# A change to a kernel

A Trainium2 kernel in Tile for eight cores. Each change is traced through the code before it is run; then its result is given, and at the end why.

## The inputs

From the reference program:

~~~python
D_MODEL = 1024
BATCH = 1
SEQ = 1024
DEPTH = 1
MIX_WIDTH = D_MODEL
RET_WIDTH = MIX_WIDTH // 2
RET_HEADS = 4
RET_HEAD_DIM = RET_WIDTH // RET_HEADS
SB_WIDTH = MIX_WIDTH - RET_WIDTH
SB_HEADS = 8
SB_HEAD_DIM = SB_WIDTH // SB_HEADS
IN_PROJ_WIDTH = 4 * RET_WIDTH + 3 * SB_WIDTH
RET_CHUNK = 128
SB_BLOCK = 128
ROPE_BASE = 10000.0
N_EXPERTS = 32
TOP_K = 4
D_FF = D_MODEL
SWIGLU_LIMIT = 7.0
SWIGLU_ALPHA = 1.702
MOE_BLOCK = 128
EPS = 1e-6
kernel_name = "hymba_retention_stickbreaking_moe"
_drawn_inputs = setup_float32
def setup_float32(seed: int = 0) -> dict:
    key = jax.random.key(0)
    ks = jax.random.split(key, 16)
    f32 = jnp.float32
    nrm = lambda k, shape, scale: jax.random.normal(k, shape, f32) * scale
    return {
        "x": nrm(ks[0], (BATCH, SEQ, D_MODEL), 1.0),
        "attn_norm_g": 1.0 + nrm(ks[1], (DEPTH, D_MODEL), 0.02),
        "w_in": nrm(ks[2], (DEPTH, D_MODEL, IN_PROJ_WIDTH), D_MODEL ** -0.5),
        "ret_norm_g": 1.0 + nrm(ks[3], (DEPTH, RET_HEADS, RET_HEAD_DIM), 0.02),
        "sb_q_norm_g": 1.0 + nrm(ks[4], (DEPTH, SB_HEAD_DIM), 0.02),
        "sb_k_norm_g": 1.0 + nrm(ks[5], (DEPTH, SB_HEAD_DIM), 0.02),
        "w_out": nrm(ks[6], (DEPTH, MIX_WIDTH, D_MODEL), MIX_WIDTH ** -0.5),
        "ffn_norm_g": 1.0 + nrm(ks[7], (DEPTH, D_MODEL), 0.02),
        "w_router": nrm(ks[8], (DEPTH, D_MODEL, N_EXPERTS), D_MODEL ** -0.5),
        "b_router": nrm(ks[9], (DEPTH, N_EXPERTS), 0.01),
        "w_gate_up": nrm(ks[10], (DEPTH, N_EXPERTS, D_MODEL, 2 * D_FF), D_MODEL ** -0.5),
        "b_gate_up": nrm(ks[11], (DEPTH, N_EXPERTS, 2 * D_FF), 0.02),
        "w_down": nrm(ks[12], (DEPTH, N_EXPERTS, D_FF, D_MODEL), D_FF ** -0.5),
        "b_down": nrm(ks[13], (DEPTH, N_EXPERTS, D_MODEL), 0.02),
    }
def setup_float32(seed=0):
    import zlib
    import numpy as np
    out = dict(_drawn_inputs(seed))
    spreads = {}
    factors = {'sb_q_norm_g': 3.553,
     'sb_k_norm_g': 3.606,
     'b_gate_up': 5.857,
     'b_down': 6.631,
     'ret_norm_g': 3.289,
     'b_router': 3.039}
    for name, (base, spread) in spreads.items():
        noise = np.random.default_rng([zlib.crc32(name.encode()), seed]).standard_normal(out[name].shape)
        drawn = base * np.exp(spread * noise) if base else spread * noise
        out[name] = __import__('jax').numpy.asarray(drawn.astype(out[name].dtype))
    for name, factor in factors.items():
        out[name] = (out[name] * factor).astype(out[name].dtype)
    return out
def setup_inputs():
    return {k: jnp.asarray(v).astype(jnp.bfloat16) for k, v in setup_float32(0).items()}
~~~

## The kernel

This version passes the check below. Lines that stand in the diff are not repeated here, as marked.

~~~python
import numpy as np
import concourse.bass as bass
import concourse.tile as tile
from concourse import mybir
F32 = mybir.dt.float32
BF = mybir.dt.bfloat16
I32 = mybir.dt.int32
AF = mybir.ActivationFunctionType
OP = mybir.AluOpType
AX = mybir.AxisListType
GROUPS = [list(range(8))]
EPS = 1e-6
CAP = 192
NB = 8
D = 1024
# ... lines 16 to 21 stand in the diff
    }
def _consts():
    import ml_dtypes
# ... lines 25 to 47 stand in the diff
    tokv[:, :, 1] = np.arange(8)[None, :]
    tokv[:, :, 2] = 1.0
    return dict(cs=cs, intra=intra.astype(np.float32), dec=dec, cb=cb, identf=ident.astype(np.float32),
                iota1=iota1, tokv=tokv.astype(bf),
                padrow=(1024 + np.arange(CAP)).reshape(-1, 1).astype(np.float32))
def kernel(tc, ins, outs):
# ... lines 54 to 149 stand in the diff
                ld(wgu[:, k, :], src[:, k, :])
            wd = wd_p.tile([128, 8, D], BF, name="wd")
            src = ins["w_down"][0][e].rearrange("(k p) c -> p k c", p=128)
            for k in range(0, 8, 2):
# ... lines 154 to 387 stand in the diff
            nc.vector.tensor_copy(tw[:, :, :, 0:3], tokv[:].unsqueeze(1).to_broadcast([128, 4, 8, 3]))
            nc.vector.tensor_copy(tw[:, :, :, 3], wt[:])
            TT(tw[:, :, :, 4], wt[:], tw[:, :, :, 3], OP.subtract)
            MT = ((0, 128), (128, CAP - 128))
            slots = []
            for e in range(4):
                S = mo.tile([128, 8, CAP], BF, name="S")
                for b in range(8):
                    TS(S[:, b, :], iota1[:], pm[:, b, e:e + 1], None, OP.is_equal)
                per = []
                for t, (o, m) in enumerate(MT):
                    pi = ps.tile([128, 5], F32, name="pi")
                    for b in range(8):
                        nc.tensor.matmul(pi[0:m], S[:, b, o:o + m], tw[:, e, b, :], start=b == 0, stop=b == 7)
                    si = m1.tile([128, 5], F32, name=f"si{e}{t}")
                    nc.vector.tensor_copy(si[0:m], pi[0:m])
                    wv = m1.tile([128, 1], F32, name=f"wv{e}{t}")
                    TT(wv[0:m], si[0:m, 3:4], si[0:m, 4:5], OP.add)
                    fi = mo.tile([128, 2], F32, name="fi")
                    STT(fi[0:m, 0:1], si[0:m, 1:2], 128.0, si[0:m, 0:1], OP.mult, OP.add)
                    STT(fi[0:m, 1:2], si[0:m, 2:3], -1.0, padr[0:m, t:t + 1], OP.mult, OP.mult)
                    STT(fi[0:m, 1:2], fi[0:m, 1:2], padr[0:m, t:t + 1], fi[0:m, 0:1], OP.add, OP.add)
                    ig = m1.tile([128, 2], I32, name=f"ig{e}{t}")
                    nc.vector.tensor_copy(ig[0:m], fi[0:m])
                    per.append((o, m, ig, wv))
                slots.append(per)
            for e in range(4):
                wgu, wd = wgus[e], wds[e]
                xgT = mo.tile([128, 8, CAP], BF, name="xgT")
                for (o, m, ig, wv) in slots[e]:
                    xg = mo.tile([128, D], BF, name="xg")
                    nc.gpsimd.indirect_dma_start(xg[0:m], None, xn_all[:, :], bass.IndirectOffsetOnAxis(ap=ig[0:m, 0:1], axis=0))
                    pt = ps.tile([128, 8, 128], BF, name="pt")
                    for k in range(8):
                        nc.tensor.transpose(pt[:, k, 0:m], xg[0:m, k * 128:(k + 1) * 128], ident[0:m, 0:m])
                    nc.vector.tensor_copy(xgT[:, :, o:o + m], pt[:, :, 0:m])
                hT = mo.tile([128, 8, CAP], BF, name="hT")
                for f in range(8):
                    pg = ps.tile([128, 2, CAP], F32, name="pg", bufs=2)
                    wv_ = wgu[:, :, f * 256:(f + 1) * 256].rearrange("p k (c t) -> p k c t", t=2)
                    for t in range(2):
                        for k in range(8):
                            nc.tensor.matmul(pg[:, t, :], wv_[:, k, :, t], xgT[:, k, :], start=k == 0, stop=k == 7)
                    ga = mo.tile([128, CAP], F32, name="ga")
                    TS(ga[:], pg[:, 0, :], bguf[:, e, f, 0:1], 7.0, OP.add, OP.min)
                    up = mo.tile([128, CAP], F32, name="up")
                    TS(up[:], pg[:, 1, :], bguf[:, e, f, 1:2], 7.0, OP.add, OP.min)
                    sgm = mo.tile([128, CAP], F32, name="sgm")
                    ACT(sgm[:], ga[:], AF.Sigmoid, scale=1.702)
                    TS(up[:], up[:], -7.0, 1.0, OP.max, OP.add)
                    TT(ga[:], ga[:], sgm[:], OP.mult)
                    TT(hT[:, f, :], ga[:], up[:], OP.mult)
                for (o, m, ig, wv) in slots[e]:
                    y = mo.tile([128, D], BF, name="y")
                    for n in range(2):
                        s = slice(n * 512, (n + 1) * 512)
                        py = ps.tile([128, 512], F32, name="py", bufs=1)
                        for f in range(8):
                            nc.tensor.matmul(py[0:m], hT[:, f, o:o + m], wd[:, f, s], start=f == 0, stop=f == 7)
                        ACT(y[0:m, s], py[0:m], AF.Copy, scale=wv[0:m])
                    nc.gpsimd.indirect_dma_start(partial[:, :], bass.IndirectOffsetOnAxis(ap=ig[0:m, 1:2], axis=0), y[0:m], None,
                                                 compute_op=OP.add)
            red = m1.tile([128, D], BF, name="red")
            from concourse.kernels.custom_comms.mesh import tile_mesh_reducescatter_device
            tile_mesh_reducescatter_device(tc, red[:], partial[0:1024, :], "R (S p) c -> S p c", replica_groups=GROUPS)
            fin = m1.tile([128, D], BF, name="fin")
            TT(fin[:], resid[:], red[:], OP.add)
            a2a(fin_all[:, :], fin[:], "R p c -> S (R p) c", kind="repeat")
            nc.sync.dma_start(out[0], fin_all[:, :])
~~~

## The check

Each version is built for the chip and then run in the instruction-level simulator with its race detector on. The run must end, and the outputs must be finite and agree with the reference within bounds. A version can fail by a data race, a semaphore race, a deadlock, NaN or inf, wrong values, a read of memory that it has not written, or a refusal by the build. The simulator fills memory that was never written with NaN and refuses most reads of bytes that still belong to an earlier tile. Tile gives a tile its slot at its first write; tiles of one tag take their slots in the order in which the code first writes them, while other ready work may be reordered; a deadlock over slots is found when the kernel is built. The race detector takes semaphore waits and drains, with what follows from them, as order. Queue order serves between TensorE's matmuls and transposes, except in the row-tile case below; on another engine it does not order a compute instruction's write after an earlier compute instruction's read, whatever the distance. It also counts as data races, when nothing orders them, two engines on one PSUM bank and 32-partition quadrant, reads included; two matmuls from different row tiles of one tiling mode into one bank and quadrant; and two Pool instructions in which different Q7 cores both read or both write the same 16 partitions, the cores being counted from each operand's start partition. A wait on an engine's compute instruction covers its earlier compute instructions. Most reads of SBUF or PSUM bytes last written under another tensor's name are refused, padding included.

## Change 1, to the kernel above

~~~diff
--- before.py
+++ after.py
@@ -16,6 +16,7 @@
 def input_shard_spec():
     ax = ("core_a", "core_b", "hbm")
     return {
+        "x": (None, ax, None),
         "w_gate_up": (None, ax, None, None),
         "b_gate_up": (None, ax, None),
         "w_down": (None, ax, None, None),
@@ -25,23 +26,29 @@
     bf = ml_dtypes.bfloat16
     half = 64
     inv = (10000.0 ** (-np.arange(half, dtype=np.float32) / np.float32(half))).astype(np.float32)
-    ang = np.arange(1024, dtype=np.float32)[:, None] * inv[None, :]
-    cs = np.stack([np.cos(ang), np.sin(ang)], 0).astype(np.float32)
-    cs = cs.reshape(2, 8, 128, half).transpose(2, 0, 1, 3).copy()
+    ang = inv[:, None] * np.arange(1024, dtype=np.float32)[None, :]
+    ang = np.concatenate([ang, ang], 0)
+    cs = np.stack([np.cos(ang), np.sin(ang)], 1).astype(np.float32)
     lg = np.log(1.0 - 2.0 ** (-5.0 - np.arange(4, dtype=np.float64)))
     n = np.arange(128)
-    diff = n[None, :] - n[:, None]
-    intra = np.where(diff >= 0, np.exp(lg[:, None, None] * np.maximum(diff, 0)), 0.0) * 128 ** -0.5
+    intra = np.where(n[None, :] >= n[:, None], 1.0, 0.0)[None] * np.exp(-lg[:, None, None] * (n[None, :, None] + 1.0)) * 128 ** -0.5
     dec = np.zeros((4, 128, 4), np.float32)
     dec[:, :, 0] = np.exp(lg[:, None] * (n + 1.0))
     dec[:, :, 1] = np.exp(lg[:, None] * (127.0 - n)) * 128 ** -0.5
     dec[:, :, 2] = np.exp(lg * 128)[:, None]
     k = np.arange(128)
     ident = np.eye(128)
-    row_gt_col = (k[:, None] > k[None, :]).astype(np.float32)
-    row_lt_col = (k[:, None] < k[None, :]).astype(np.float32)
+    nge = -(k[:, None] > k[None, :]).astype(np.float32)
+    rlt = (k[:, None] < k[None, :]).astype(np.float32)
     ones = np.ones((128, 128))
-    cb = np.stack([ident, row_gt_col, row_lt_col, ones], 1).astype(bf)
+    bd = np.zeros((128, 128))
+    bd[:64, :64] = 1
+    bd[64:, 64:] = 1
+    psw = np.zeros((128, 128))
+    psw[k[64:], k[64:] - 64] = -1.0
+    psw[k[:64], k[:64] + 64] = 1.0
+    mneg = np.where(k[:, None] < k[None, :], 0.0, -30000.0)
+    cb = np.stack([ident, nge, rlt, ones, -ones, bd, psw, mneg], 1).astype(bf)
     iota1 = np.tile(np.arange(1, CAP + 1, dtype=np.float32)[None, :], (128, 1)).astype(bf)
     tokv = np.zeros((128, 8, 3), np.float32)
     tokv[:, :, 0] = k[:, None]
@@ -54,96 +61,114 @@
     nc = tc.nc
     out = outs[0]
     C = {k: nc.inline_tensor(v, name="c_" + k) for k, v in _consts().items()}
-    pid = nc.sync.partition_id()
-    hd = nc.sync.snap(pid // 2)
     TT = nc.vector.tensor_tensor
     TS = nc.vector.tensor_scalar
     STT = nc.vector.scalar_tensor_tensor
     ACT = nc.scalar.activation
+    MM = nc.tensor.matmul
+    GT = nc.gpsimd.tensor_tensor
+    PSUM = bass.MemoryType.PSUM
     partial = nc.dram_tensor("partial", [1024 + CAP, D], BF)
     xn_all = nc.dram_tensor("xn_all", [1024, D], BF)
     fin_all = nc.dram_tensor("fin_all", [1024, D], BF)
-    def bcast_rows(ap_1d, p=128):
-        return ap_1d.unsqueeze(0).to_broadcast([p] + list(ap_1d.shape))
+    def a2a(outt, inn, pattern, kind="rearrange"):
+        with tc.collective(replica_groups=GROUPS, shared_outs=[outt], sems=1) as cc:
+            (rv,) = cc.sems
+            inc = cc.remote_dma_broadcast_einops(outt, inn, remote_sem=rv, **{kind: pattern})
+            cc.wait_inc(rv, inc, acquire=[outt])
     from contextlib import ExitStack
     es = ExitStack()
     with es:
+        nc.scalar.preload_act_table_set("natural_log_exp_and_others")
         cst = es.enter_context(tc.tile_pool(name="cst", bufs=1))
         wgu_p = es.enter_context(tc.tile_pool(name="wgu", bufs=2))
         wd_p = es.enter_context(tc.tile_pool(name="wd", bufs=2))
         ld = nc.sync.dma_start
-        cb = cst.tile([128, 4, 128], BF, name="cb")
-        nc.scalar.dma_start(cb[:], C["cb"][:, :, :])
-        ident, rgt, rlt, ones = (cb[:, i, :] for i in range(4))
+        lda = nc.scalar.dma_start
+        ldg = nc.gpsimd.dma_start
         att = ExitStack()
         ap_ = att.enter_context(tc.tile_pool(name="att", bufs=1))
-        xp = att.enter_context(tc.tile_pool(name="xp", bufs=3))
-        xbs = [xp.tile([128, D], BF, name="xb") for _ in range(2)]
+        x_own = cst.tile([128, D], BF, name="x_own")
+        ld(x_own[:], ins["x"][0])
+        g1 = ap_.tile([128, D], BF, name="g1")
+        lda(g1[:], ins["attn_norm_g"][0:1, :].to_broadcast([128, D]))
+        cb = cst.tile([128, 8, 128], BF, name="cb")
+        lda(cb[:], C["cb"][:, :, :])
+        ident, nge, rlt, ones, nones, bd, psw, mneg = (cb[:, i, :] for i in range(8))
+        epst = cst.tile([128, 1], F32, name="epst")
+        nc.vector.memset(epst[:], EPS)
+        pid = nc.sync.partition_id()
+        hd = nc.sync.snap(pid // 2)
         w_sb = ap_.tile([128, NB, 576], BF, name="w_sb")
-        xr = ins["x"][0].rearrange("(b p) d -> p b d", p=128)
         wr = ins["w_in"][0].rearrange("(k p) c -> p k c", p=128)
-        for b in range(2):
-            ld(xbs[b][:], xr[:, b, :])
         o64 = nc.sync.snap(pid * 64)
         o128 = nc.sync.snap(hd * 128)
-        for dst, n, off, base in ((0, 128, o128, 0), (128, 128, o128, 512), (256, 64, o64, 1024),
-                                  (320, 64, o64, 3072), (384, 64, o64, 1536), (448, 64, o64, 2048), (512, 64, o64, 2560)):
+        for dst, n, off, base in ((0, 64, o64, 2048), (64, 64, o64, 2560), (128, 128, o128, 0), (256, 128, o128, 512),
+                                  (384, 64, o64, 1024), (448, 64, o64, 3072), (512, 64, o64, 1536)):
             ld(w_sb[:, :, dst:dst + n], wr[:, :, bass.ds(off + base, n)])
-        for b in range(2, 8):
-            xbs.append(xp.tile([128, D], BF, name="xb"))
-            ld(xbs[b][:], xr[:, b, :])
-        g1 = cst.tile([128, 8], BF, name="g1")
-        nc.scalar.dma_start(g1[:], ins["attn_norm_g"][0].rearrange("(k p) -> p k", p=128), allow_slow_non_contiguous=True)
-        g1f = cst.tile([128, 8], F32, name="g1f")
-        nc.vector.tensor_copy(g1f[:], g1[:])
-        cs = ap_.tile([128, 2, 8, 64], F32, name="cs")
-        nc.scalar.dma_start(cs[:], C["cs"][:, :, :, :])
+        gcol = cst.tile([128, 2], BF, name="gcol")
+        ldg(gcol[0:64, 0:1], ins["sb_q_norm_g"].rearrange("a d -> d a"), allow_slow_non_contiguous=True)
+        ldg(gcol[64:128, 0:1], ins["sb_k_norm_g"].rearrange("a d -> d a"), allow_slow_non_contiguous=True)
+        gcf = cst.tile([128, 1], F32, name="gcf")
+        nc.gpsimd.tensor_scalar(gcf[0:64], gcol[0:64, 0:1], 0.125, None, OP.mult)
+        nc.gpsimd.tensor_copy(gcf[64:128], gcol[64:128, 0:1])
+        cs = ap_.tile([128, 2, 1024], F32, name="cs")
         intra = ap_.tile([128, 128], F32, name="intra")
+        dec = ap_.tile([128, 4], F32, name="dec")
         ld(intra[:], C["intra"][bass.ds(hd, 1), :, :].rearrange("a p f -> (a p) f"))
-        dec = ap_.tile([128, 4], F32, name="dec")
         ld(dec[:], C["dec"][bass.ds(hd, 1), :, :].rearrange("a p f -> (a p) f"))
-        gq = cst.tile([128, 3, 64], BF, name="gq")
-        nc.scalar.dma_start(gq[:, 0, :], ins["sb_q_norm_g"][0:1, :].to_broadcast([128, 64]))
-        nc.scalar.dma_start(gq[:, 1, :], ins["sb_k_norm_g"][0:1, :].to_broadcast([128, 64]))
-        rng = ins["ret_norm_g"].rearrange("a h d -> a (h d)")
-        ld(gq[:, 2, :], rng[:, bass.ds(o64, 64)].to_broadcast([128, 64]))
-        x_own = cst.tile([128, D], BF, name="x_own")
-        ld(x_own[:], ins["x"][0][bass.ds(nc.sync.snap(pid * 128), 128), :])
-        identf = cst.tile([128, 128], F32, name="identf")
-        nc.scalar.dma_start(identf[:], C["identf"][:, :])
-        wo_r = ap_.tile([128, 4, D], BF, name="wo_r")
-        wo_s = ap_.tile([64, 8, D], BF, name="wo_s")
-        nc.scalar.dma_start(wo_r[:], ins["w_out"][0][0:512].rearrange("(k p) d -> p k d", p=128))
-        nc.scalar.dma_start(wo_s[:], ins["w_out"][0][512:1024].rearrange("(k p) d -> p k d", p=64))
-        g2 = ap_.tile([128, D], BF, name="g2")
-        nc.scalar.dma_start(g2[:], ins["ffn_norm_g"][0:1, :].to_broadcast([128, D]))
-        wrt = ap_.tile([128, 8, 32], BF, name="wrt")
-        nc.scalar.dma_start(wrt[:], ins["w_router"][0].rearrange("(k p) e -> p k e", p=128))
-        brt = ap_.tile([1, 32], BF, name="brt")
-        nc.scalar.dma_start(brt[:], ins["b_router"][0:1, :])
-        bdn = ap_.tile([32, D], BF, name="bdn")
-        nc.scalar.dma_start(bdn[:], ins["b_down"][0])
-        bgu = cst.tile([128, 4, 8, 2], BF, name="bgu")
-        for e in range(4):
-            nc.scalar.dma_start(bgu[:, e], ins["b_gate_up"][0][e].rearrange("(f p t) -> p f t", p=128, t=2),
-                                allow_slow_non_contiguous=True)
-        bguf = cst.tile([128, 4, 8, 2], F32, name="bguf")
-        nc.gpsimd.tensor_copy(bguf[:], bgu[:])
-        iota1 = cst.tile([128, CAP], BF, name="iota1")
-        nc.scalar.dma_start(iota1[:], C["iota1"][:, :])
-        tokv = cst.tile([128, 8, 3], BF, name="tokv")
-        nc.scalar.dma_start(tokv[:], C["tokv"][:, :, :])
-        padr = cst.tile([128, 2], F32, name="padr")
-        nc.scalar.dma_start(padr[:, 0:1], C["padrow"][0:128])
-        nc.scalar.dma_start(padr[0:CAP - 128, 1:2], C["padrow"][128:CAP])
-        epst = cst.tile([128, 1], F32, name="epst")
-        nc.vector.memset(epst[:], EPS)
-        zt = cst.tile([128, 512], BF, name="zt")
-        nc.gpsimd.memset(zt[:], 0.0)
-        for i in range((1024 + CAP) // 64):
-            nc.gpsimd.dma_start(partial[i * 64:(i + 1) * 64, :].rearrange("p (h c) -> (p h) c", h=2), zt[:])
+        gr = ap_.tile([128, 64], BF, name="gr")
+        ld(gr[:], ins["ret_norm_g"].rearrange("a h d -> a (h d)")[:, bass.ds(o64, 64)].to_broadcast([128, 64]))
+        xTs = [ap_.tile([128, 512], BF, name=f"xTs{i}") for i in range(2)]
+        xT = [ap_.tile([128, 8, 4, 128], BF, name=f"xT{i}") for i in range(2)]
+        qkT = ap_.tile([128, 1024], BF, name="qkT")
+        kT = ap_.tile([64, 1024], BF, name="kT")
+        wk = att.enter_context(tc.tile_pool(name="wk", bufs=2))
+        ps_ctx = tc.tile_pool(name="ps", bufs=1, space=PSUM)
+        ps = ps_ctx.__enter__()
+        def bank():
+            return ps.tile([128, 512], F32, name="A", bufs=5)
+        junk = ap_.tile([128, D], BF, name="junk")
+        s1 = ap_.tile([128, 1], F32, name="s1")
+        ACT(junk[:], x_own[:], AF.Square, accum_out=s1[:])
+        ACT(s1[:], s1[:], AF.Ln, bias=epst[:], scale=1.0 / D)
+        ACT(s1[:], s1[:], AF.Exp, scale=-0.5)
+        xno = ap_.tile([128, D], BF, name="xno")
+        for i in range(2):
+            s = slice(i * 512, (i + 1) * 512)
+            STT(xno[:, s], x_own[:, s], s1[:], g1[:, s], OP.mult, OP.mult)
+            tp = ps.tile([128, 4, 128], BF, name="A", bufs=5)
+            for k in range(4):
+                nc.tensor.transpose(tp[:, k, :], xno[:, i * 512 + k * 128:i * 512 + (k + 1) * 128], ident)
+            nc.scalar.copy(xTs[i][:], tp[:].rearrange("p k t -> p (k t)"))
+        outs_ = [t[:].rearrange("p r k t -> p r (k t)") for t in xT]
+        with tc.collective(replica_groups=GROUPS, shared_outs=outs_, sems=2) as cc:
+            incs = [cc.remote_dma_broadcast_einops(outs_[i], xTs[i][:], remote_sem=cc.sems[i], repeat="R p f -> S p R f")
+                    for i in range(2)]
+            for i in range(2):
+                cc.wait_inc(cc.sems[i], incs[i], acquire=[outs_[i]])
+        lda(cs[:, 0, :], C["cs"][:, 0, :])
+        lda(cs[:, 1, :], C["cs"][:, 1, :])
+        fm = [bank() for _ in range(5)] + [ps.tile([128, 512], F32, name="po")]
+        for i in range(2):
+            for j in range(6):
+                t, h = divmod(j, 2)
+                for k in range(4):
+                    MM(fm[j][:], w_sb[:, i * 4 + k, t * 128:(t + 1) * 128], xT[i][:, 4 * h:4 * h + 4, k, :],
+                       start=i == 0 and k == 0, stop=i == 1 and k == 3)
+        for h in range(2):
+            s = slice(h * 512, (h + 1) * 512)
+            q2 = wk.tile([128, 512], BF, name="q2")
+            ACT(q2[:], fm[h][:], AF.Square)
+            pst = ps.tile([128, 512], F32, name="B", bufs=2)
+            MM(pst[:], bd, q2[:], start=True, stop=True)
+            rsd = wk.tile([128, 512], F32, name="rsd")
+            ACT(rsd[:], pst[:], AF.Ln, bias=epst[:], scale=1.0 / 64)
+            ACT(rsd[:], rsd[:], AF.Exp, scale=-0.5)
+            STT(qkT[:, s], fm[h][:], gcf[:], rsd[:], OP.mult, OP.mult)
+            ld(kT[:, s], qkT[64:128, s])
         wgus, wds = [], []
-        for e in range(4):
+        def load_expert(e):
             wgu = wgu_p.tile([128, 8, 2048], BF, name="wgu")
             src = ins["w_gate_up"][0][e].rearrange("(k p) c -> p k c", p=128)
             for k in range(8):
@@ -154,234 +179,284 @@
                 ld(wd[:, k:k + 2, :], src[:, k:k + 2, :])
             wgus.append(wgu)
             wds.append(wd)
-        for k in range(8):
-            TS(w_sb[:, k, :], w_sb[:, k, :], g1f[:, k:k + 1], None, OP.mult)
-        gqk = cst.tile([128, 64], F32, name="gqk")
-        STT(gqk[:], gq[:, 0, :], 0.125, gq[:, 1, :], OP.mult, OP.mult)
+        wo = ap_.tile([128, 8, D], BF, name="wo")
+        for k in range(0, 8, 2):
+            ld(wo[:, k:k + 2, :], ins["w_out"][0].rearrange("(k p) d -> p k d", p=128)[:, k:k + 2, :])
+        g2 = ap_.tile([128, D], BF, name="g2")
+        ld(g2[:], ins["ffn_norm_g"][0:1, :].to_broadcast([128, D]))
+        g2c = ap_.tile([128, 8], BF, name="g2c")
+        ld(g2c[:], ins["ffn_norm_g"][0].rearrange("(k p) -> p k", p=128), allow_slow_non_contiguous=True)
+        wrt = ap_.tile([128, 8, 32], BF, name="wrt")
+        ld(wrt[:], ins["w_router"][0].rearrange("(k p) e -> p k e", p=128))
+        brt = ap_.tile([128, 32], BF, name="brt")
+        ld(brt[:], ins["b_router"][0:1, :].to_broadcast([128, 32]))
+        bdn = ap_.tile([32, D], BF, name="bdn")
+        ld(bdn[:], ins["b_down"][0])
+        identf = cst.tile([128, 128], F32, name="identf")
+        ld(identf[:], C["identf"][:, :])
+        iota1 = cst.tile([128, CAP], BF, name="iota1")
+        ld(iota1[:], C["iota1"][:, :])
+        tokv = cst.tile([128, 8, 3], BF, name="tokv")
+        ld(tokv[:], C["tokv"][:, :, :])
+        padr = cst.tile([128, 2], F32, name="padr")
+        ld(padr[:, 0:1], C["padrow"][0:128])
+        ld(padr[0:CAP - 128, 1:2], C["padrow"][128:CAP])
+        bgu = cst.tile([128, 4, 8, 2], BF, name="bgu")
+        for e in range(4):
+            ld(bgu[:, e], ins["b_gate_up"][0][e].rearrange("(f p t) -> p f t", p=128, t=2), allow_slow_non_contiguous=True)
+        load_expert(0)
+        bguf = cst.tile([128, 4, 8, 2], F32, name="bguf")
+        nc.gpsimd.tensor_copy(bguf[:], bgu[:])
+        wrf = ap_.tile([128, 8, 32], F32, name="wrf")
+        GT(wrf[:], wrt[:], g2c[:].unsqueeze(2).to_broadcast([128, 8, 32]), OP.mult)
         ret_send = ap_.tile([128, 8, 66], BF, name="ret_send")
         ret_recv = ap_.tile([128, 8, 66], BF, name="ret_recv")
-        sb_send = ap_.tile([64, 8, 128], BF, name="sb_send")
-        sb_recv = ap_.tile([64, 8, 128], BF, name="sb_recv")
-        sqT = ap_.tile([128, NB, 128], BF, name="sqT")
-        skT = ap_.tile([128, NB, 128], BF, name="skT")
-        slT = ap_.tile([64, NB, 128], BF, name="slT")
-        sv = ap_.tile([128, NB, 64], BF, name="sv")
-        st = ap_.tile([128, 64], F32, name="st")
-        stb = ap_.tile([128, 64], BF, name="stb")
+        sb_send = ap_.tile([128, 8, 64], BF, name="sb_send")
+        sb_recv = ap_.tile([128, 8, 64], BF, name="sb_recv")
+        rT = [ap_.tile([128, 1024], BF, name=f"rT{t}") for t in range(2)]
+        vv = ap_.tile([128, 8, 128], BF, name="vv")
+        rg = ap_.tile([128, 8, 64], F32, name="rg")
+        slg = ap_.tile([128, 8, 64], F32, name="slg")
+        kd = ap_.tile([128, 8, 128], BF, name="kd")
+        sc = ap_.tile([128, 8, 128], BF, name="sc")
+        st = ap_.tile([128, 8, 64], F32, name="st")
+        stb = ap_.tile([128, 8, 64], BF, name="stb")
         rss = ap_.tile([128, 8], F32, name="rss")
-        with tc.tile_pool(name="wk", bufs=2) as wk, tc.tile_pool(name="big", bufs=1) as big, \
-                tc.tile_pool(name="ps", bufs=1, space=bass.MemoryType.PSUM) as ps:
-            for b in range(NB):
-                junk = wk.tile([128, D], BF, name="junk", bufs=1)
-                ssq = wk.tile([128, 1], F32, name="ssq")
-                ACT(junk[:], xbs[b][:], AF.Square, accum_out=ssq[:])
-                rs = wk.tile([128, 1], F32, name="rs")
-                ACT(rs[:], ssq[:], AF.Ln, bias=epst[:], scale=1.0 / D)
-                ACT(rs[:], rs[:], AF.Exp, scale=-0.5)
-                xt_ps = ps.tile([128, 8, 128], BF, name="xt_ps")
+        pr_holder = {}
+        def rot_mul(t, h):
+            s = slice(h * 512, (h + 1) * 512)
+            ab = wk.tile([128, 2, 512], BF, name="ab")
+            for i in range(2):
+                TT(ab[:, i, :], fm[2 + 2 * t + h][:], cs[:, i, s], OP.mult)
+            pr_holder[(t, h)] = ab
+        def rot_mm(t, h):
+            s = slice(h * 512, (h + 1) * 512)
+            ab = pr_holder[(t, h)]
+            pb = ps.tile([128, 512], F32, name="B", bufs=2)
+            MM(pb[:], ident, ab[:, 0, :], start=True, stop=False)
+            MM(pb[:], psw, ab[:, 1, :], start=False, stop=True)
+            nc.scalar.copy(rT[t][:, s], pb[:])
+        def vg(b2):
+            pv = ps.tile([128, 2, 192], F32, name="B", bufs=2)
+            for bb in range(2):
+                b = b2 * 2 + bb
                 for k in range(8):
-                    nc.tensor.transpose(xt_ps[:, k, :], xbs[b][:, k * 128:(k + 1) * 128], ident)
-                xT = wk.tile([128, 8, 128], BF, name="xT")
-                nc.vector.tensor_copy(xT[:], xt_ps[:])
-                pa = ps.tile([128, 256], F32, name="pa")
-                pb = ps.tile([128, 320], F32, name="pb")
-                for k in range(8):
-                    nc.tensor.matmul(pa[:], xT[:, k, :], w_sb[:, k, 0:256], start=k == 0, stop=k == 7)
-                    nc.tensor.matmul(pb[:], xT[:, k, :], w_sb[:, k, 256:576], start=k == 0, stop=k == 7)
-                qk = wk.tile([128, 4, 64], F32, name="qk")
-                ACT(qk[:].rearrange("p a b -> p (a b)"), pa[:], AF.Copy, scale=rs[:])
-                vv = wk.tile([128, 128], BF, name="vv")
-                ACT(vv[:], pb[:, 0:128], AF.Copy, scale=rs[:])
-                sg = wk.tile([128, 192], F32, name="sg")
-                ACT(sg[:], pb[:, 128:320], AF.Copy, scale=rs[:])
-                nc.gpsimd.tensor_copy(sv[:, b, :], vv[:, 64:128])
-                t1 = wk.tile([128, 4, 64], F32, name="t1")
-                t2 = wk.tile([128, 4, 64], F32, name="t2")
-                rqk = wk.tile([128, 2, 2, 64], BF, name="rqk")
-                TT(t1[:], qk[:], cs[:, 0:1, b, :].to_broadcast([128, 4, 64]), OP.mult)
-                nc.gpsimd.tensor_tensor(t2[:], qk[:], cs[:, 1:2, b, :].to_broadcast([128, 4, 64]), OP.mult)
-                t1v = t1[:].rearrange("p (a h) f -> p a h f", h=2)
-                t2v = t2[:].rearrange("p (a h) f -> p a h f", h=2)
-                TT(rqk[:, :, 0, :], t1v[:, :, 0, :], t2v[:, :, 1, :], OP.subtract)
-                TT(rqk[:, :, 1, :], t2v[:, :, 0, :], t1v[:, :, 1, :], OP.add)
-                rq = rqk[:, 0].rearrange("p h f -> p (h f)")
-                rk = rqk[:, 1].rearrange("p h f -> p (h f)")
-                kd = wk.tile([128, 128], BF, name="kd")
-                nc.gpsimd.tensor_scalar(kd[:], rk, dec[:, 1:2], None, OP.mult)
-                sq2 = wk.tile([128, 2, 64], F32, name="sq2")
-                s2 = sg[:, 64:192].rearrange("p (a f) -> p a f", a=2)
-                TT(sq2[:], s2, s2, OP.mult)
-                qs = wk.tile([128, 2], F32, name="qs")
-                nc.vector.tensor_reduce(qs[:], sq2[:], AX.X, OP.add)
-                ACT(qs[:], qs[:], AF.Ln, bias=epst[:], scale=1.0 / 64)
-                ACT(qs[:], qs[:], AF.Exp, scale=-0.5)
-                qn = wk.tile([128, 2, 64], F32, name="qn")
-                STT(qn[:, 0, :], s2[:, 0, :], qs[:, 0:1], gqk[:], OP.mult, OP.mult)
-                TS(qn[:, 1, :], s2[:, 1, :], qs[:, 1:2], None, OP.mult)
-                qc = wk.tile([128, 2, 64], BF, name="qc")
-                kc = wk.tile([128, 3, 64], BF, name="kc")
-                nc.vector.tensor_copy(qc[:, 0, :], qn[:, 0, :])
-                TT(qc[:, 1, :], qn[:, 0, :], qc[:, 0, :], OP.subtract)
-                nc.vector.tensor_copy(kc[:, 0:2, :], qn[:, 1:2, :].to_broadcast([128, 2, 64]))
-                TT(kc[:, 2, :], qn[:, 1, :], kc[:, 0, :], OP.subtract)
-                tp = ps.tile([128, 5, 128], BF, name="xt_ps")
-                nc.tensor.transpose(tp[:, 0, :], qc[:].rearrange("p a f -> p (a f)"), ident)
-                nc.tensor.transpose(tp[:, 1, :], kc[:, 0:2, :].rearrange("p a f -> p (a f)"), ident)
-                nc.tensor.transpose(tp[0:64, 4, :], kc[:, 2, :], ident)
-                nc.tensor.transpose(tp[:, 2, :], rq, ident)
-                nc.tensor.transpose(tp[:, 3, :], rk, ident)
-                rT = wk.tile([128, 2, 128], BF, name="rT")
-                nc.vector.tensor_copy(sqT[:, b, :], tp[:, 0, :])
-                nc.vector.tensor_copy(skT[:, b, :], tp[:, 1, :])
-                nc.vector.tensor_copy(slT[:, b, :], tp[0:64, 4, :])
-                nc.scalar.copy(rT[:], tp[:, 2:4, :])
-                rp = ps.tile([128, 384], F32, name="rp")
-                nc.tensor.matmul(rp[:, 0:128], rT[:, 1, :], rT[:, 0, :], start=True, stop=True)
-                sc = wk.tile([128, 128], BF, name="sc")
-                TT(sc[:], rp[:, 0:128], intra[:], OP.mult)
-                nc.tensor.matmul(rp[:, 128:192], sc[:], vv[:, 0:64], start=True, stop=True)
-                r = wk.tile([128, 64], F32, name="r")
-                if b > 0:
-                    nc.tensor.matmul(rp[:, 192:256], rT[:, 0, :], stb[:], start=True, stop=True)
-                    cr = wk.tile([128, 64], F32, name="cr")
-                    ACT(cr[:], rp[:, 192:256], AF.Copy, scale=dec[:, 0:1])
-                    TT(r[:], rp[:, 128:192], cr[:], OP.add)
-                else:
-                    nc.vector.tensor_copy(r[:], rp[:, 128:192])
-                if b < 7:
-                    nc.tensor.matmul(rp[:, 256:320], kd[:], vv[:, 0:64], start=True, stop=True)
-                    if b == 0:
-                        nc.vector.tensor_copy(st[:], rp[:, 256:320])
-                    else:
-                        STT(st[:], st[:], dec[:, 2:3], rp[:, 256:320], OP.mult, OP.add)
-                    nc.vector.tensor_copy(stb[:], st[:])
-                sl = wk.tile([128, 64], F32, name="sl")
-                ACT(sl[:], sg[:, 0:64], AF.Exp, scale=-1.0)
-                TS(sl[:], sl[:], 1.0, None, OP.add)
-                nc.vector.reciprocal(sl[:], sl[:])
-                TT(sl[:], sl[:], sg[:, 0:64], OP.mult)
-                TT(sl[:], sl[:], gq[:, 2, :], OP.mult)
-                TT(ret_send[:, b, 0:64], sl[:], r[:], OP.mult)
-                jr = wk.tile([128, 64], F32, name="jr")
-                ACT(jr[:], r[:], AF.Square, accum_out=rss[:, b:b + 1])
-                W = (b + 1) * 128
-                z = ps.tile([128, 1024], F32, name="z")
-                for j in range(b + 1):
-                    nc.tensor.matmul(z[:, j * 128:(j + 1) * 128], skT[:, j, :], sqT[:, b, :], start=True, stop=False)
-                    nc.tensor.matmul(z[:, j * 128:(j + 1) * 128], slT[:, j, :], sqT[0:64, b, :], start=False, stop=True)
-                le = big.tile([128, 1024], F32, name="le")
-                ACT(le[:, 0:W], z[:, 0:W], AF.Abs)
-                ACT(le[:, 0:W], le[:, 0:W], AF.Exp, scale=-1.0)
-                ACT(le[:, 0:W], le[:, 0:W], AF.Ln, bias=1.0)
-                sp = big.tile([128, 1024], BF, name="sp", bufs=2)
-                STT(sp[:, 0:W], z[:, 0:W], 0.0, le[:, 0:W], OP.max, OP.add)
-                dg = slice(b * 128, (b + 1) * 128)
-                nc.gpsimd.tensor_tensor(sp[:, dg], sp[:, dg], rlt, OP.mult)
-                STT(le[:, 0:W], z[:, 0:W], 0.0, le[:, 0:W], OP.min, OP.subtract)
-                R = ps.tile([128, 1024], F32, name="z")
-                for j in range(b + 1):
-                    o = R[:, j * 128:(j + 1) * 128]
-                    nc.tensor.matmul(o, rgt, sp[:, j * 128:(j + 1) * 128], start=True, stop=j == b)
-                    for j2 in range(j + 1, b + 1):
-                        nc.tensor.matmul(o, ones, sp[:, j2 * 128:(j2 + 1) * 128], start=False, stop=j2 == b)
-                TT(le[:, 0:W], le[:, 0:W], R[:, 0:W], OP.subtract)
-                w = big.tile([128, 1024], BF, name="w")
-                ACT(w[:, 0:W], le[:, 0:W], AF.Exp)
-                nc.gpsimd.tensor_tensor(w[:, dg], w[:, dg], rlt, OP.mult)
-                po = ps.tile([64, 128], F32, name="po")
-                for j in range(b + 1):
-                    nc.tensor.matmul(po[:], sv[:, j, :], w[:, j * 128:(j + 1) * 128], start=j == 0, stop=j == b)
-                nc.vector.tensor_copy(sb_send[:, b, :], po[:])
-        nc.vector.tensor_copy(ret_send[:, :, 64], rss[:])
-        TT(ret_send[:, :, 65], rss[:], ret_send[:, :, 64], OP.subtract)
-        def a2a(outt, inn, pattern, **kw):
-            with tc.collective(replica_groups=GROUPS, shared_outs=[outt], sems=1) as cc:
-                (rv,) = cc.sems
-                inc = cc.remote_dma_broadcast_einops(outt, inn, remote_sem=rv, **{kw.get("kind", "rearrange"): pattern})
-                cc.wait_inc(rv, inc, acquire=[outt])
-        a2a(ret_recv[:], ret_send[:], "R P S F -> S P R F")
+                    MM(pv[:, bb, :], xT[k // 4][:, b, k % 4, :], w_sb[:, k, 384:576], start=k == 0, stop=k == 7)
+            b = b2 * 2
+            nc.vector.tensor_copy(vv[:, b:b + 2, :], pv[:, :, 0:128])
+            nc.scalar.copy(rg[:, b:b + 2, :], pv[:, :, 128:192])
+        def gate():
+            ACT(slg[:], rg[:], AF.Exp, scale=-1.0)
+            nc.gpsimd.tensor_scalar(slg[:], slg[:], 1.0, None, OP.add)
+            nc.vector.reciprocal(slg[:], slg[:])
+            GT(rg[:], rg[:], gr[:].unsqueeze(1).to_broadcast([128, 8, 64]), OP.mult)
+            GT(slg[:], slg[:], rg[:], OP.mult)
+        def kdt():
+            tp = ps.tile([128, 8, 128], BF, name="B", bufs=2)
+            for b in range(8):
+                nc.tensor.transpose(tp[:, b, :], rT[1][:, b * 128:(b + 1) * 128], ident)
+            ACT(kd[:], tp[:], AF.Copy, scale=dec[:, 1:2])
+        def scores(h):
+            pb = ps.tile([128, 4, 128], F32, name="B", bufs=2)
+            for i in range(4):
+                b = slice((h * 4 + i) * 128, (h * 4 + i + 1) * 128)
+                MM(pb[:, i, :], rT[1][:, b], rT[0][:, b], start=True, stop=True)
+            TT(sc[:, h * 4:h * 4 + 4, :], pb[:], intra[:].unsqueeze(1).to_broadcast([128, 4, 128]), OP.mult)
+        def kvs():
+            pb = ps.tile([128, 8, 64], F32, name="B", bufs=2)
+            for b in range(7):
+                MM(pb[:, b, :], kd[:, b, :], vv[:, b, 0:64], start=True, stop=True)
+            nc.vector.tensor_copy(st[:, 1, :], pb[:, 0, :])
+            for b in range(1, 7):
+                STT(st[:, b + 1, :], st[:, b, :], dec[:, 2:3], pb[:, b, :], OP.mult, OP.add)
+            nc.gpsimd.tensor_copy(stb[:, 1:8, :], st[:, 1:8, :])
+        def rout():
+            pb = ps.tile([128, 8, 64], F32, name="B", bufs=2)
+            for b in range(8):
+                MM(pb[:, b, :], sc[:, b, :], vv[:, b, 0:64], start=True, stop=b == 0)
+                if b:
+                    MM(pb[:, b, :], rT[0][:, b * 128:(b + 1) * 128], stb[:, b, :], start=False, stop=True)
+            STT(ret_send[:, :, 0:64], pb[:], dec[:, 0:1], slg[:], OP.mult, OP.mult)
+            r2 = wk.tile([128, 8, 64], F32, name="r2")
+            ACT(r2[:], pb[:], AF.Square, scale=dec[:, 0:1])
+            nc.vector.tensor_reduce(rss[:], r2[:], AX.X, OP.add)
+            nc.vector.tensor_copy(ret_send[:, :, 64], rss[:])
+            TT(ret_send[:, :, 65], rss[:], ret_send[:, :, 64], OP.subtract)
+            a2a(ret_recv[:], ret_send[:], "R P S F -> S P R F")
+        po = None
+        pairs = [(q, k) for q in range(8) for k in range(q, -1, -1)]
+        pidx = {p: i for i, p in enumerate(pairs)}
+        spb = ap_.tile([128, 36, 128], BF, name="spb")
+        NCH = 9
+        zs, les, wws = {}, {}, {}
+        def sb1(c):
+            z = bank()
+            for i in range(4):
+                q, k = pairs[c * 4 + i]
+                MM(z[:, i * 128:(i + 1) * 128], kT[:, k * 128:(k + 1) * 128], qkT[0:64, q * 128:(q + 1) * 128],
+                   start=True, stop=q != k)
+                if q == k:
+                    MM(z[:, i * 128:(i + 1) * 128], ident, mneg, start=False, stop=True)
+            le = wk.tile([128, 512], F32, name="le", bufs=3)
+            TS(le[:], z[:], 0.0, -1.0, OP.abs_max, OP.mult)
+            ACT(le[:], le[:], AF.Exp)
+            ACT(le[:], le[:], AF.Ln, bias=1.0)
+            zs[c], les[c] = z, le
+        def sb2(c):
+            z, le = zs[c], les[c]
+            STT(spb[:, c * 4:c * 4 + 4, :].rearrange("p a b -> p (a b)"), z[:], 0.0, le[:], OP.max, OP.add)
+            ls = wk.tile([128, 512], BF, name="ls")
+            STT(ls[:], z[:], 0.0, le[:], OP.min, OP.subtract)
+            R = bank()
+            MM(R[:], ident, ls[:], start=True, stop=False)
+            MM(R[:], nge, spb[:, c * 4:c * 4 + 4, :], start=False, stop=False)
+            ops = []
+            i = 0
+            while i < 4:
+                q, k = pairs[c * 4 + i]
+                j = i
+                while j < 4 and pairs[c * 4 + j][0] == q:
+                    j += 1
+                for k2 in range(q, k, -1):
+                    ops.append((i, j, pidx[(q, k2)]))
+                for t in range(i, j - 1):
+                    ops.append((t + 1, j, c * 4 + t))
+                i = j
+            for n_, (a, b, src) in enumerate(ops):
+                MM(R[:, a * 128:b * 128], nones, spb[:, src:src + 1, :].to_broadcast([128, b - a, 128]), start=False,
+                   stop=n_ == len(ops) - 1)
+            ww = wk.tile([128, 4, 128], BF, name="ww")
+            ACT(ww[:].rearrange("p a b -> p (a b)"), R[:], AF.Exp)
+            wws[c] = ww
+        def sb3(c):
+            for i in range(4):
+                q, k = pairs[c * 4 + i]
+                if k == q:
+                    pr_holder[("po", q)] = True
+                MM(pr_holder["po"][:, q, :], wws[c][:, i, :], vv[:, k, 64:128], start=k == q, stop=k == 0)
+                if k == 0 and q % 2 == 1:
+                    nc.vector.tensor_copy(sb_send[:, q - 1:q + 1, :], pr_holder["po"][:, q - 1:q + 1, :])
+        extra = {
+            0: [lambda: rot_mul(0, 0), lambda: rot_mul(0, 1)],
+            1: [lambda: rot_mul(1, 0), lambda: rot_mul(1, 1), lambda: vg(0), lambda: vg(1)],
+            2: [lambda: rot_mm(0, 0), lambda: rot_mm(0, 1), lambda: vg(2)],
+            3: [lambda: rot_mm(1, 0), lambda: rot_mm(1, 1), lambda: vg(3)],
+            4: [gate, kdt, lambda: scores(0)],
+            5: [lambda: scores(1), kvs],
+            6: [rout],
+        }
+        for c in range(NCH + 2):
+            if c < NCH:
+                sb1(c)
+            for f in extra.get(c, []):
+                f()
+            if 1 <= c <= NCH:
+                sb2(c - 1)
+            if c >= 2:
+                if c == 2:
+                    pr_holder["po"] = ps.tile([128, 8, 64], F32, name="po")
+                sb3(c - 2)
+        ps_ctx.__exit__(None, None, None)
         a2a(sb_recv[:], sb_send[:], "R P S F -> S P R F")
         resid = cst.tile([128, D], F32, name="resid")
         xn = cst.tile([128, D], BF, name="xn")
-        WT = cst.tile([32, 128], F32, name="WT")
-        W4 = cst.tile([4, 8, 128], F32, name="W4")
-        with tc.tile_pool(name="ow", bufs=1) as ow, tc.tile_pool(name="ps2", bufs=1, space=bass.MemoryType.PSUM) as ps:
+        Wd = cst.tile([128, 8, 4], F32, name="Wd")
+        W4 = cst.tile([128, 8, 4], F32, name="W4")
+        with tc.tile_pool(name="ow", bufs=1) as ow, tc.tile_pool(name="ps2", bufs=1, space=PSUM) as ps:
             rsq = ow.tile([128, 4], F32, name="rsq")
             sv_ = ret_recv[:, :, 64:66].rearrange("p (h t) o -> p h t o", t=2)
             nc.vector.tensor_reduce(rsq[:], sv_, AX.XY, OP.add)
             ACT(rsq[:], rsq[:], AF.Ln, bias=epst[:], scale=1.0 / 128)
             ACT(rsq[:], rsq[:], AF.Exp, scale=-0.5)
-            rn = ow.tile([128, 4, 128], BF, name="rn")
-            for h in range(4):
-                TS(rn[:, h, :].rearrange("p (t f) -> p t f", t=2), ret_recv[:, 2 * h:2 * h + 2, 0:64], rsq[:, h:h + 1], None, OP.mult)
+            mixT = ow.tile([128, 8, 128], BF, name="mixT")
+            rn = ow.tile([128, 4, 2, 64], BF, name="rn")
+            TT(rn[:], ret_recv[:, :, 0:64].rearrange("p (h t) f -> p h t f", t=2),
+               rsq[:].unsqueeze(2).unsqueeze(3).to_broadcast([128, 4, 2, 64]), OP.mult)
             tp = ps.tile([128, 8, 128], BF, name="tp")
             for h in range(4):
-                nc.tensor.transpose(tp[:, h, :], rn[:, h, :], ident)
-            rnT = ow.tile([128, 4, 128], BF, name="rnT")
-            nc.vector.tensor_copy(rnT[:], tp[:, 0:4, :])
-            po = ps.tile([128, D], F32, name="po2")
+                nc.tensor.transpose(tp[:, h, :], rn[:, h].rearrange("p t f -> p (t f)"), ident)
+            nc.vector.tensor_copy(mixT[:, 0:4, :], tp[:, 0:4, :])
+            p2 = [ps.tile([128, 512], F32, name=f"p2{n}") for n in range(2)]
+            pT = [ps.tile([128, 4, 128], F32, name=f"pT{n}") for n in range(2)]
+            def outproj(hs, first, last):
+                for k in range(8):
+                    o = pT[k // 4][:, k % 4, :]
+                    if first:
+                        MM(o, x_own[:, k * 128:(k + 1) * 128], ident, start=True, stop=False)
+                    for h in hs:
+                        MM(o, wo[:, h, k * 128:(k + 1) * 128], mixT[:, h, :], start=False, stop=last and h == hs[-1])
+                for n in range(2):
+                    s = slice(n * 512, (n + 1) * 512)
+                    if first:
+                        MM(p2[n][:], ident, x_own[:, s], start=True, stop=False)
+                    for h in hs:
+                        MM(p2[n][:], mixT[:, h, :], wo[:, h, s], start=False, stop=last and h == hs[-1])
+            outproj([0, 1, 2, 3], True, False)
+            sbv = sb_recv[:].rearrange("p r f -> p (r f)")
+            for h in range(4):
+                nc.tensor.transpose(tp[:, 4 + h, :], sbv[:, h * 128:(h + 1) * 128], ident)
+            nc.vector.tensor_copy(mixT[:, 4:8, :], tp[:, 4:8, :])
+            outproj([4, 5, 6, 7], False, True)
+            x2T = ow.tile([128, 8, 128], F32, name="x2T")
+            nc.vector.tensor_copy(x2T[:, 0:4, :], pT[0][:])
+            nc.scalar.copy(x2T[:, 4:8, :], pT[1][:])
+            pl = ps.tile([128, 32], F32, name="pl")
+            for k in range(8):
+                MM(pl[:], x2T[:, k, :], wrf[:, k, :], start=k == 0, stop=k == 7)
+            jk = ow.tile([128, 512], BF, name="jk")
+            ss2 = ow.tile([128, 2], F32, name="ss2")
             for n in range(2):
-                s = slice(n * 512, (n + 1) * 512)
-                for h in range(4):
-                    nc.tensor.matmul(po[:, s], rnT[:, h, :], wo_r[:, h, s], start=h == 0, stop=False)
-                for h in range(8):
-                    nc.tensor.matmul(po[:, s], sb_recv[:, h, :], wo_s[:, h, s], start=False, stop=h == 7)
-            x2 = ow.tile([128, D], F32, name="x2")
-            TT(x2[:], po[:], x_own[:], OP.add)
-            jk = ow.tile([128, D], BF, name="jk")
+                ACT(jk[:], p2[n][:], AF.Square, accum_out=ss2[:, n:n + 1])
             ssq = ow.tile([128, 1], F32, name="ssq")
-            ACT(jk[:], x2[:], AF.Square, accum_out=ssq[:])
+            TT(ssq[:], ss2[:, 0:1], ss2[:, 1:2], OP.add)
             ACT(ssq[:], ssq[:], AF.Ln, bias=epst[:], scale=1.0 / D)
             ACT(ssq[:], ssq[:], AF.Exp, scale=-0.5)
-            STT(xn[:], x2[:], ssq[:], g2[:], OP.mult, OP.mult)
-            a2a(xn_all[:, :], xn[:], "R p c -> S (R p) c", kind="repeat")
-            tp2 = ps.tile([128, 8, 128], BF, name="tp")
-            for k in range(8):
-                nc.tensor.transpose(tp2[:, k, :], xn[:, k * 128:(k + 1) * 128], ident)
-            xnT = ow.tile([128, 8, 128], BF, name="xnT")
-            nc.vector.tensor_copy(xnT[:], tp2[:])
-            pl = ps.tile([128, 32], F32, name="pl")
-            for k in range(8):
-                nc.tensor.matmul(pl[:], xnT[:, k, :], wrt[:, k, :], start=k == 0, stop=False)
-            nc.tensor.matmul(pl[:], ones[0:1, :], brt[:], start=False, stop=True)
             lg = ow.tile([128, 32], F32, name="lg")
-            nc.vector.tensor_copy(lg[:], pl[:])
+            STT(lg[:], pl[:], ssq[:], brt[:], OP.mult, OP.add)
             t8 = ow.tile([128, 8], F32, name="t8")
             nc.vector.max(t8[:], lg[:])
             nmx = ow.tile([128, 1], F32, name="nmx")
             TS(nmx[:], t8[:, 0:1], -1.0, None, OP.mult)
             ee = ow.tile([128, 32], F32, name="ee")
             ACT(ee[:], lg[:], AF.Exp, bias=nmx[:])
-            Wd = ow.tile([128, 32], F32, name="Wd")
             ws = ow.tile([128, 1], F32, name="ws")
-            STT(Wd[:], lg[:], t8[:, 3:4], ee[:], OP.is_ge, OP.mult, accum_out=ws[:])
+            wdv = Wd[:].rearrange("p a b -> p (a b)")
+            STT(wdv, lg[:], t8[:, 3:4], ee[:], OP.is_ge, OP.mult, accum_out=ws[:])
             nc.vector.reciprocal(ws[:], ws[:])
-            TS(Wd[:], Wd[:], ws[:], None, OP.mult)
-            pw = ps.tile([32, 128], F32, name="pw")
-            nc.tensor.transpose(pw[:], Wd[:], identf[:])
-            nc.vector.tensor_copy(WT[:], pw[:])
-            a2a(W4[:], WT[:], "R (S a) t -> S a R t")
-            WTb = ow.tile([32, 128], BF, name="WTb")
-            nc.scalar.copy(WTb[:], WT[:])
-            pbd = ps.tile([128, D], F32, name="po2")
+            TS(wdv, wdv, ws[:], None, OP.mult)
             for n in range(2):
                 s = slice(n * 512, (n + 1) * 512)
-                nc.tensor.matmul(pbd[:, s], WTb[:], bdn[:, s], start=True, stop=True)
-            TT(resid[:], pbd[:], x2[:], OP.add)
+                STT(xn[:, s], p2[n][:], ssq[:], g2[:, s], OP.mult, OP.mult)
+            with tc.collective(replica_groups=GROUPS, shared_outs=[W4[:], xn_all[:, :]], sems=2) as cc:
+                i0 = cc.remote_dma_broadcast_einops(W4[:], Wd[:], remote_sem=cc.sems[0], rearrange="R p S a -> S p R a")
+                i1 = cc.remote_dma_broadcast_einops(xn_all[:, :], xn[:], remote_sem=cc.sems[1], repeat="R p c -> S (R p) c")
+                cc.wait_inc(cc.sems[0], i0, acquire=[W4[:]])
+                cc.wait_inc(cc.sems[1], i1, acquire=[xn_all[:, :]])
+            pw = ps.tile([32, 128], F32, name="pw")
+            nc.tensor.transpose(pw[:], wdv, identf[:])
+            WTb = ow.tile([32, 128], BF, name="WTb")
+            nc.scalar.copy(WTb[:], pw[:])
+            for n in range(2):
+                s = slice(n * 512, (n + 1) * 512)
+                MM(p2[n][:], WTb[:], bdn[:, s], start=False, stop=True, skip_group_check=True)
+                nc.scalar.copy(resid[:, s], p2[n][:])
+        zt = cst.tile([128, 512], BF, name="zt")
+        nc.gpsimd.memset(zt[:], 0.0)
+        for i in range((1024 + CAP) // 64):
+            ld(partial[i * 64:(i + 1) * 64, :].rearrange("p (h c) -> (p h) c", h=2), zt[:])
         att.close()
+        for e in range(1, 4):
+            load_expert(e)
         with tc.tile_pool(name="mo", bufs=2) as mo, tc.tile_pool(name="mo1", bufs=1) as m1, \
-                tc.tile_pool(name="ps3", bufs=1, space=bass.MemoryType.PSUM) as ps:
-            pwt = ps.tile([128, 8, 4], F32, name="pwt")
-            for b in range(8):
-                nc.tensor.transpose(pwt[:, b, :], W4[:, b, :], identf[0:4, 0:4])
+                tc.tile_pool(name="ps3", bufs=1, space=PSUM) as ps:
             wt = m1.tile([128, 4, 8], F32, name="wt")
-            nc.vector.tensor_copy(wt[:], pwt[:].rearrange("p b e -> p e b"))
+            nc.vector.tensor_copy(wt[:], W4[:].rearrange("p b e -> p e b"))
             mk = m1.tile([128, 8, 4], BF, name="mk")
-            TS(mk[:], pwt[:], 0.0, None, OP.is_gt)
+            TS(mk[:], W4[:], 0.0, None, OP.is_gt)
             pp = ps.tile([128, 8, 4], F32, name="pp")
-            nc.tensor.matmul(pp[:], rlt, mk[:], start=True, stop=False)
+            MM(pp[:], rlt, mk[:], start=True, stop=False)
             for b in range(7):
-                nc.tensor.matmul(pp[:, b + 1:, :], ones, mk[:, b:b + 1, :].to_broadcast([128, 7 - b, 4]), start=False, stop=b == 6)
+                MM(pp[:, b + 1:, :], ones, mk[:, b:b + 1, :].to_broadcast([128, 7 - b, 4]), start=False, stop=b == 6)
             pm = m1.tile([128, 8, 4], F32, name="pm")
             STT(pm[:], pp[:], 1.0, mk[:], OP.add, OP.mult)
             tw = m1.tile([128, 4, 8, 5], BF, name="tw")
~~~

### Trace

1. The diff, hunk by hunk.
- Spec: `x` is sharded on its row axis, so a core holds 128 rows.
- Constants: `cs` is feature-major, `cb` has eight matrices, and `intra` and the masks are new.
- Load and norm: each core normalises its rows, transposes them into `xTs`, and broadcasts into `xT` with two semaphores. `fm` takes five `A` slots plus `po`.
- Expert loads: expert 0 is loaded early; 1 to 3 come after `att.close()`.
- Attention: 36 pairs in nine chunks through tags `A` (5), `B` (2) and `po` (1), with retention work in `extra`.
- Output: `outproj` runs in two phases into `p2` and the transposed `pT`; the router reads `x2T`. `W4` and `xn_all` travel in one collective.
- MoE head: `W4` is used directly, without transposes.

2. Constants and shapes. With x local, `ld(x_own[:], ins["x"][0])` is 128 by 1024. `psw[k[64:], k[64:]-64] = -1` makes output f < 64 equal a·cos minus the upper half times sin, and the other half add; this is the same rotation as the removed subtract and add. `intra` carries exp(-lg(m+1)) and `rout` multiplies by exp(lg(n+1)), giving lg(n-m). Values agree.

3. PSUM space. `A` 5 + `B` 2 + `po` 1 = 8 banks. In `ps2`: `tp`, two `p2`, two `pT`, `pl`, `pw` = 7. Both fit.

4. SBUF space. `ap_` adds up to 99,652 bytes per partition (largest: `xT` 16,384, `wo` 16,384, `w_sb` 9,216, `spb` 9,216, `cs` 8,192). `wk` is 24,576, `cst` about 12,870, `ow` about 8,700. removed Is this a refusal? Before `att.close()` only `load_expert(0)` writes those pools, and a tile gets its slot at its first write. The second slots are first written after the close. Live bytes are then 244,100 - 49,152 = 194,948, which fits by 18 KB. If the build reserved both slots at once it would refuse; the printed lines do not show such a reservation, so a residual doubt stays here.

5. Slots of `ab` (bufs=2). Writes come in order (0,0), (0,1), (1,0), (1,1). The third write, at c=1, needs `rot_mm(0, 0)` of c=2 to finish. Does that wait on the third write? `rot_mm(0, 0)` needs the first `ab` and a `B` slot. The `B` order is pst, pst, vg(0), vg(1), rot_mm(0,0). The vg copies need only `xT` and `w_sb`, so ready work proceeds and no cycle forms.

6. Slots of `A` and `po`. `fm[0]` and `fm[1]` are released by the qkT STT, so z0 and z1 enter; `fm[2]` and `fm[3]` are released by the first rot_muls, so R0 enters. `fm[5]` is released by `rot_mul(1, 1)`, before `pr_holder["po"]` is first written at c=2. `le` has 3 slots, and at most two chunks are between sb1 and sb2. `ww` holds chunks c-1 and c-2, two slots. These orders hold.

7. Stick-breaking chunks by hand. Chunk 0 has pairs (0,0), (1,1), (1,0), (2,2): the only op is t=1, adding `spb[1]` to column block 2. Chunk 1 is (2,1), (2,0), (3,3), (3,2): `spb[3]` goes to blocks 0 and 1, `spb[4]` to block 1, `spb[6]` to block 3. Chunk 8 is (7,3) to (7,0), using sources for k2 = 7 to 4, all earlier. `R` opens with one whole-bank `start=True`, so later partial adds find set bits. In `sb3`, query groups run one after another, each ending at k=0 before the next starts; later starts leave its data alone. `vv` blocks arrive before use: sb3(0) at c=2 needs blocks 0 to 2, vg(0) and vg(1) ran at c=1.

8. Small PSUM groups elsewhere. In `rot_mm` one start covers the bank. In `rout`, block b issues its start and its single add before block b+1 starts. `vg` finishes eight k for bb=0 before bb=1. `sb1` adds `mneg` directly after its start. None resumes an older group after a neighbour's start.

9. `outproj` needs the same question. `pT` is `[128, 4, 128]` F32, 2,048 bytes: one bank holds four column groups. First call: k=0 does `MM(o, x_own..., ident, start=True, stop=False)` and four adds with `start=False`; then k=1 issues `start=True` in the same bank, then k=2 and k=3. The Trainium skill's PSUM page says a first matmul clears the written bits of the whole 2 KiB bank over the quadrants written, while leaving data. After k=3, blocks 0, 1 and 2 have their bits clear; only block 3 is set. The second bank ends alike for k=4 to 7.

10. Second call: `outproj([4, 5, 6, 7], False, True)` issues no start. For k=0, h=4 finds clear bits and overwrites the sum of x_own and heads 0 to 3; h=5 to 7 then accumulate onto that. The same happens for k=1, 2, 4, 5 and 6. Only k=3 and 7 keep the full sum. Could a reorder repair it? TensorE queue order has k=3's start before the second call, which itself waits on `mixT[:, 4:8]`, written after the stick-breaking exchange. Any order of the four starts leaves at most one block per bank intact, and resuming is needed in every block.

11. Consequence. `x2T` copies both banks and `pl` multiplies it by `wrf`, so six of eight feature blocks lack the residual and the retention contribution. The logits, the top four and the gate weights in `Wd` are wrong but finite; `t8` and `ws` remain well formed. The `p2` path keeps one start per bank, so `xn` and `resid` keep their sums, including the later `bdn` add with `skip_group_check=True`; yet `bdn` is mixed with wrong `WTb`.

12. Does something stop earlier? `skip_group_check` shows that some check on groups exists; whether it refuses a start beside an open group is not shown. New GpSimd operands (`slg`, `rg`, `wrf`, `gcf`, `stb` and their inputs) are SBUF only. Each STT has at most one PSUM input. Wrongly routed counts may also exceed `CAP`, but `iota1` only goes to 192, so extra tokens drop rather than index outside.

13. Weighing: the lost partial sums in `pT` are certain on every schedule and reach every token's expert choice, far beyond a rounding bound. Space and the group check are possible earlier stops that the printed lines do not establish. The forecast is finite but wrong values.

Verdict before the run: it gives wrong values (chance of passing: 7 in 100).

### Result

The version was refused by the build.

~~~text
ValueError: Not enough space for pool "wk" with 24 kb per partition, max_allocated=0 in MemoryType.SB. There was 1.78125 kb per partition left
Pool allocated at kernel.py:142
~~~

## Trying a fix

Opening "wk" asks for 24 kb per partition where 1.78125 kb are left. `wgu_p` and `wd_p` with `bufs=2` already hold 98,304 bytes, although only `load_expert(0)` uses them before `att.close()`; step 4's first-write argument fails because a pool reserves all its slots. The enlarged `ap_` set this off. The second slots can be reserved after the close, so the second pair of pools opens there and experts alternate.

Two hidden faults, the second only suspected, are mended too. Steps 9 and 10 hold: `pT` gets one opening matmul of zeros over each bank, and no later start. The new Pool `tensor_copy` on `gcf[64:128]` counts its cores from partition 64, so core 0 touches partitions that core 4 serves in full-height Pool work, which is a race only when nothing orders the two; it moves to the Vector engine.

~~~diff
--- before.py
+++ after.py
@@ -82,6 +82,7 @@
         nc.scalar.preload_act_table_set("natural_log_exp_and_others")
         cst = es.enter_context(tc.tile_pool(name="cst", bufs=1))
-        wgu_p = es.enter_context(tc.tile_pool(name="wgu", bufs=2))
-        wd_p = es.enter_context(tc.tile_pool(name="wd", bufs=2))
+        wgu_p = es.enter_context(tc.tile_pool(name="wgu", bufs=1))
+        wd_p = es.enter_context(tc.tile_pool(name="wd", bufs=1))
+        wpools = [(wgu_p, wd_p)]
         ld = nc.sync.dma_start
         lda = nc.scalar.dma_start
@@ -112,5 +113,5 @@
         gcf = cst.tile([128, 1], F32, name="gcf")
         nc.gpsimd.tensor_scalar(gcf[0:64], gcol[0:64, 0:1], 0.125, None, OP.mult)
-        nc.gpsimd.tensor_copy(gcf[64:128], gcol[64:128, 0:1])
+        nc.vector.tensor_copy(gcf[64:128], gcol[64:128, 0:1])
         cs = ap_.tile([128, 2, 1024], F32, name="cs")
         intra = ap_.tile([128, 128], F32, name="intra")
@@ -170,9 +171,9 @@
         wgus, wds = [], []
         def load_expert(e):
-            wgu = wgu_p.tile([128, 8, 2048], BF, name="wgu")
+            wgu = wpools[e % 2][0].tile([128, 8, 2048], BF, name="wgu")
             src = ins["w_gate_up"][0][e].rearrange("(k p) c -> p k c", p=128)
             for k in range(8):
                 ld(wgu[:, k, :], src[:, k, :])
-            wd = wd_p.tile([128, 8, D], BF, name="wd")
+            wd = wpools[e % 2][1].tile([128, 8, D], BF, name="wd")
             src = ins["w_down"][0][e].rearrange("(k p) c -> p k c", p=128)
             for k in range(0, 8, 2):
@@ -379,11 +380,16 @@
             p2 = [ps.tile([128, 512], F32, name=f"p2{n}") for n in range(2)]
             pT = [ps.tile([128, 4, 128], F32, name=f"pT{n}") for n in range(2)]
+            z0 = ow.tile([128, 128], BF, name="z0")
+            nc.vector.memset(z0[:], 0.0)
             def outproj(hs, first, last):
                 for k in range(8):
                     o = pT[k // 4][:, k % 4, :]
                     if first:
-                        MM(o, x_own[:, k * 128:(k + 1) * 128], ident, start=True, stop=False)
+                        if k % 4 == 0:
+                            MM(pT[k // 4][:].rearrange("p k t -> p (k t)"), z0[:], x_own[:, 0:512], start=True, stop=False)
+                        MM(o, x_own[:, k * 128:(k + 1) * 128], ident, start=False, stop=False)
                     for h in hs:
-                        MM(o, wo[:, h, k * 128:(k + 1) * 128], mixT[:, h, :], start=False, stop=last and h == hs[-1])
+                        MM(o, wo[:, h, k * 128:(k + 1) * 128], mixT[:, h, :], start=False,
+                           stop=last and h == hs[-1] and k % 4 == 3)
                 for n in range(2):
                     s = slice(n * 512, (n + 1) * 512)
@@ -446,4 +452,6 @@
             ld(partial[i * 64:(i + 1) * 64, :].rearrange("p (h c) -> (p h) c", h=2), zt[:])
         att.close()
+        wpools.append((es.enter_context(tc.tile_pool(name="wgu1", bufs=1)),
+                       es.enter_context(tc.tile_pool(name="wd1", bufs=1))))
         for e in range(1, 4):
             load_expert(e)
~~~

One expert's slots free 48 kb, so "wk" finds 49.78125 kb and leaves 25.78125 kb, enough for `ow` at about 9 kb. After the close the second pair takes attention's space. The zero matmul adds nothing and sets the bits of each `pT` bank, the pattern that `pp` uses already. Remaining risks are a build rule, a slot deadlock in the `A` and `B` tags, or a race in the large rewritten attention, none of which has run yet. Chance of passing: 66 in 100.

The patched version stopped with an error in the simulator.

~~~text
concourse.bass_interp.WorkerFailure: Worker process crashed during simulation: 1 (exit code 1), 2 (exit code 1), 3 (exit code 1), 4 (exit code 1), 5 (exit code 1), 6 (exit code 1), 7 (exit code 1), 8 (exit code 1)
Worker 1 raised NotImplementedError: DVE TensorScalarPtr wait:S[PE_88]>=115 out=[dt.float32@le_321_set:[[512, 128], [1, 512]]] in=[dt.float32@A_313_set:[[512, 128], [1, 512]], 0, -1] op0=AluOpType.abs_max reverse0=False op1=AluOpType.mult reverse1=False apply_transpose=False is_tensor_scalar_addr=False is_scalar_tensor_tensor=False is_tensor_tensor_scan=False negate_second_output=False  update:S[DVE_88]++1 layer=timed_kernel: abs_max has no VectorE implementation on trn2 (neuron-cc rejects it); use GpSimd
(The other workers' errors are in this exception's `raised`, and on stderr.)
~~~

### A second try, on top of the first

The first try's space fault is gone: the build ends and the simulator runs into the attention. A fault that it hid now shows, one that neither the trace nor the first patch dealt with. Workers 1 to 8 crash, and the message prints worker 1's operation: a Vector instruction from the float32 tag `A` to `le`, 128 by 512, with scalars 0 and -1 and operations abs_max and mult. It is `TS(le[:], z[:], 0.0, -1.0, OP.abs_max, OP.mult)` in `sb1`, which the change added; abs_max has no VectorE implementation on trn2. The suggested GpSimd cannot serve, because `z` lies in PSUM. The repair can supply exp(-|z|) from an engine that reads PSUM. The removed code did so on ScalarE, with `AF.Abs` and then `AF.Exp` at `scale=-1.0`. No other printed line uses abs_max.

~~~diff
--- before.py
+++ after.py
@@ -300,6 +300,6 @@
                     MM(z[:, i * 128:(i + 1) * 128], ident, mneg, start=False, stop=True)
             le = wk.tile([128, 512], F32, name="le", bufs=3)
-            TS(le[:], z[:], 0.0, -1.0, OP.abs_max, OP.mult)
-            ACT(le[:], le[:], AF.Exp)
+            ACT(le[:], z[:], AF.Abs)
+            ACT(le[:], le[:], AF.Exp, scale=-1.0)
             ACT(le[:], le[:], AF.Ln, bias=1.0)
             zs[c], les[c] = z, le
~~~

ScalarE may read PSUM, and the passing kernel used the same two activations on `z`, so the values are those intended, masked entries included: exp(-30000) is 0 and its logarithm term vanishes. No slot, bank or byte count changes. What remains is code not yet reached: the rest of the chunks, the two-phase `outproj` with its zero opening, the joint collective and the expert loads from two pool pairs. A race or a rounding bound there could still fail it. Chance of passing: 70 in 100.

The patched version passed the check.

The check passes, so the space fault and the abs_max stop are cured; the patched version was not run on a chip. Both weight slots and the two-phase `outproj` stay. What is given up is the Vector engine's share in forming exp(-|z|), which ScalarE now does. No run tested the `pT` hunk alone. Nor did any run show that the Pool copy of `gcf[64:128]` was one of "Two hidden faults"; that move is unproven.

## Why change 1 failed

A tile pool is reserved whole when it is opened, with every `bufs` slot of every tag, written or not; the first refusal bears this out. Before the change the attention's pools were smaller, and the `with` block closed `wk` and `big` before `ow` opened.

An operation must also exist on its engine: the second run shows that the simulator stops at abs_max on the Vector engine, and its message says that neuron-cc rejects it. The old ScalarE pair avoided it.

On a chip. The build refuses this version, so no program exists and nothing reaches a chip.

The trace in hindsight. Step 4 went wrong. It formed a total above the limit, then removed 49,152 bytes because "a tile gets its slot at its first write". That rule says when a tile takes a slot; the step assumed that it also says when a pool takes its memory. It left the refusal as "a residual doubt", and step 13 ranked it below a later fault.

No step asked whether the Vector engine can do `OP.abs_max`. With the space mended, the second run stopped in `sb1`, so the forecast of finite but wrong values would not have been met even then.

The fault of steps 9 to 11 follows from the bank-wide clear, but no run isolates it. The patched version opens each `pT` bank once. The "certain on every schedule" of step 13 applies only to a program that is built, gets that far and is not stopped by the check on groups that step 12 leaves open.

To carry over. When a change opens or enlarges an SBUF pool, or keeps one open longer, add every tag times its `bufs` for all pools open at once, counting slots not yet written, and compare with the usable partition size. For each operation that the change brings in, also ask whether its engine has it and can reach the operands.
